# Re-hosting of the deferred adaLN weight loads among the weight chunks of the plan

A Trainium2 kernel in raw Bass, reviewed for correctness before it was run.

## The reference

~~~python
import math
import jax, jax.numpy as jnp
from jax import lax
import numpy as np
D_MODEL = 1024
BATCH = 1
SEQ = 128
DEPTH = 2
DEC_BATCH = 1
DEC_SEQ = 512
PAST_LEN = 128
GRID_W = 64
N_BRANCH = 4
BRANCH_W = 256
CONV_W = 3
GQA_HEADS = 4
GQA_KV_HEADS = 2
GQA_GROUP = GQA_HEADS // GQA_KV_HEADS
GQA_HEAD_DIM = 64
RET_HEADS = 4
RET_KEY_DIM = 64
RET_VAL_DIM = 64
RET_CHUNK = 128
DIFF_HEADS = 4
DIFF_HEAD_DIM = 32
Q_BLOCK = 128
ROPE_THETA = 10000.0
EPS = 1e-6
GQA_Q_W = GQA_HEADS * GQA_HEAD_DIM
GQA_KV_W = GQA_KV_HEADS * GQA_HEAD_DIM
RET_QK_W = RET_HEADS * RET_KEY_DIM
RET_V_W = RET_HEADS * RET_VAL_DIM
DIFF_QK_W = DIFF_HEADS * 2 * DIFF_HEAD_DIM
DIFF_V_W = DIFF_HEADS * 2 * DIFF_HEAD_DIM
IN_WIDTHS = (
    BRANCH_W, BRANCH_W, BRANCH_W, BRANCH_W,
    GQA_Q_W, GQA_KV_W, GQA_KV_W, BRANCH_W,
    RET_QK_W, RET_QK_W, RET_V_W, BRANCH_W,
    DIFF_QK_W, DIFF_QK_W, DIFF_V_W, BRANCH_W,
)
IN_W = sum(IN_WIDTHS)
kernel_name = "hybrid_prefix_diffusion_step"
def split_points():
    return [int(s) for s in np.cumsum(IN_WIDTHS)[:-1]]
def rms_norm(x, gain=None):
    xf = x.astype(jnp.float32)
    y = xf * lax.rsqrt(jnp.mean(xf * xf, axis=-1, keepdims=True) + EPS)
    if gain is not None:
        y = y * gain.astype(jnp.float32)
    return y.astype(x.dtype)
def axial_rope_tables(n_tokens, head_dim):
    rows = n_tokens // GRID_W
    row = jnp.repeat(jnp.arange(rows, dtype=jnp.float32), GRID_W)
    col = jnp.tile(jnp.arange(GRID_W, dtype=jnp.float32), rows)
    n_axis = head_dim // 4
    inv_freq = ROPE_THETA ** (-jnp.arange(n_axis, dtype=jnp.float32) / n_axis)
    ang = jnp.concatenate([row[:, None] * inv_freq, col[:, None] * inv_freq], axis=-1)
    return jnp.cos(ang), jnp.sin(ang)
def apply_rope(x, cos, sin):
    half = x.shape[-1] // 2
    shape = (1, x.shape[1]) + (1,) * (x.ndim - 3) + (half,)
    cos = cos.reshape(shape).astype(x.dtype)
    sin = sin.reshape(shape).astype(x.dtype)
    x1, x2 = x[..., :half], x[..., half:]
    return jnp.concatenate([x1 * cos - x2 * sin, x1 * sin + x2 * cos], axis=-1)
def map_query_blocks(fn, q):
    B, T = q.shape[:2]
    nb = T // Q_BLOCK
    qb = jnp.moveaxis(q.reshape((B, nb, Q_BLOCK) + q.shape[2:]), 1, 0)
    out = lax.map(fn, qb)
    return jnp.moveaxis(out, 0, 1).reshape((B, T) + out.shape[3:])
def gqa_attention(q, k, v):
    scale = GQA_HEAD_DIM ** -0.5
    def block(qb):
        s = jnp.einsum("bqhgd,bshd->bhgqs", qb, k).astype(jnp.float32) * scale
        p = jax.nn.softmax(s, axis=-1).astype(v.dtype)
        return jnp.einsum("bhgqs,bshd->bqhgd", p, v)
    return map_query_blocks(block, q)
def diff_attention(q, k, v, lam):
    scale = DIFF_HEAD_DIM ** -0.5
    def block(qb):
        s = jnp.einsum("bqhcd,bshcd->bhcqs", qb, k).astype(jnp.float32) * scale
        p = jax.nn.softmax(s, axis=-1)
        a = (p[:, :, 0] - lam * p[:, :, 1]).astype(v.dtype)
        return jnp.einsum("bhqs,bshe->bqhe", a, v)
    return map_query_blocks(block, q)
def short_conv_mixer(b_gate, c_gate, u, conv_w):
    g = c_gate * u
    gp = jnp.pad(g, ((0, 0), (1, 1), (0, 0)))
    y = gp[:, :-2] * conv_w[0] + gp[:, 1:-1] * conv_w[1] + gp[:, 2:] * conv_w[2]
    return b_gate * y
def retention_chunkwise(q, k, v, log_gamma, s0):
    B, T, H, _ = q.shape
    dv = v.shape[-1]
    n_chunks = T // RET_CHUNK
    pos = jnp.arange(RET_CHUNK, dtype=jnp.float32)
    lg = log_gamma.astype(jnp.float32)
    rel = pos[:, None] - pos[None, :]
    decay_mask = jnp.where(rel >= 0, jnp.exp(lg[:, None, None] * jnp.maximum(rel, 0.0)), 0.0)
    q_decay = jnp.exp(lg[None, :] * (pos[:, None] + 1.0))
    k_decay = jnp.exp(lg[None, :] * (RET_CHUNK - 1.0 - pos[:, None]))
    chunk_decay = jnp.exp(lg * RET_CHUNK)
    def to_chunks(a):
        a = a.astype(jnp.float32)
        return jnp.moveaxis(a.reshape(B, n_chunks, RET_CHUNK, H, a.shape[-1]), 1, 0)
    def step(S, blk):
        qc, kc, vc = blk
        scores = jnp.einsum("bihd,bjhd->bhij", qc, kc) * decay_mask
        o = jnp.einsum("bhij,bjhe->bihe", scores, vc)
        o = o + jnp.einsum("bihd,bhde->bihe", qc, S) * q_decay[None, :, :, None]
        S = S * chunk_decay[None, :, None, None] + jnp.einsum(
            "bjhd,bjhe->bhde", kc * k_decay[None, :, :, None], vc)
        return S, o
    s_final, o = lax.scan(step, s0.astype(jnp.float32), (to_chunks(q), to_chunks(k), to_chunks(v)))
    o = jnp.moveaxis(o, 0, 1).reshape(B, T, H, dv)
    return o, s_final
def mixer_sublayer(h, p, lambda_init, rope_gqa, rope_diff, cached):
    latent = cached is not None
    B, T, _ = h.shape
    z = h @ p["w_in"]
    (a_bg, a_cg, a_in, a_gate, g_q, g_k, g_v, g_gate,
     r_q, r_k, r_v, r_gate, d_q, d_k, d_v, d_gate) = jnp.split(z, split_points(), axis=-1)
    y_a = short_conv_mixer(a_bg, a_cg, a_in, p["conv_w"])
    gq = rms_norm(g_q.reshape(B, T, GQA_KV_HEADS, GQA_GROUP, GQA_HEAD_DIM), p["gqa_q_gain"])
    gk = rms_norm(g_k.reshape(B, T, GQA_KV_HEADS, GQA_HEAD_DIM), p["gqa_k_gain"])
    gv = g_v.reshape(B, T, GQA_KV_HEADS, GQA_HEAD_DIM)
    if latent:
        gq = apply_rope(gq, *rope_gqa)
        gk_all = jnp.concatenate([cached[0].astype(gk.dtype), apply_rope(gk, *rope_gqa)], axis=1)
        gv_all = jnp.concatenate([cached[1].astype(gv.dtype), gv], axis=1)
    else:
        gk_all, gv_all = gk, gv
    y_b = gqa_attention(gq, gk_all, gv_all).reshape(B, T, GQA_Q_W)
    rq = r_q.reshape(B, T, RET_HEADS, RET_KEY_DIM)
    rk = r_k.reshape(B, T, RET_HEADS, RET_KEY_DIM) * (RET_KEY_DIM ** -0.5)
    rv = r_v.reshape(B, T, RET_HEADS, RET_VAL_DIM)
    log_g = jax.nn.log_sigmoid(p["ret_decay"].astype(jnp.float32))
    if latent:
        s_fwd, s_bwd = cached[4][:, 0], cached[4][:, 1]
    else:
        s_fwd = s_bwd = jnp.zeros((B, RET_HEADS, RET_KEY_DIM, RET_VAL_DIM), jnp.float32)
    o_f, sf_new = retention_chunkwise(rq, rk, rv, log_g[0], s_fwd)
    o_b, sb_new = retention_chunkwise(jnp.flip(rq, 1), jnp.flip(rk, 1), jnp.flip(rv, 1), log_g[1], s_bwd)
    o_r = (o_f + jnp.flip(o_b, 1)).astype(h.dtype)
    y_c = rms_norm(o_r).reshape(B, T, RET_V_W)
    dq = d_q.reshape(B, T, DIFF_HEADS, 2, DIFF_HEAD_DIM)
    dk = d_k.reshape(B, T, DIFF_HEADS, 2, DIFF_HEAD_DIM)
    dv = d_v.reshape(B, T, DIFF_HEADS, 2 * DIFF_HEAD_DIM)
    lam_p = p["diff_lambda"].astype(jnp.float32)
    lam = jnp.exp(jnp.sum(lam_p[0] * lam_p[1])) - jnp.exp(jnp.sum(lam_p[2] * lam_p[3])) + lambda_init
    if latent:
        dq = apply_rope(dq, *rope_diff)
        dk_all = jnp.concatenate([cached[2].astype(dk.dtype), apply_rope(dk, *rope_diff)], axis=1)
        dv_all = jnp.concatenate([cached[3].astype(dv.dtype), dv], axis=1)
    else:
        dk_all, dv_all = dk, dv
    o_d = diff_attention(dq, dk_all, dv_all, lam)
    y_d = (rms_norm(o_d, p["diff_norm_gain"]) * (1.0 - lambda_init)).reshape(B, T, DIFF_V_W)
    branches = (y_a * jax.nn.silu(a_gate), y_b * jax.nn.silu(g_gate),
                y_c * jax.nn.silu(r_gate), y_d * jax.nn.silu(d_gate))
    gates = jax.nn.sigmoid(h @ p["w_mgate"])
    merged = None
    for i, y in enumerate(branches):
        term = gates[..., i * D_MODEL:(i + 1) * D_MODEL] * (y @ p["w_branch"][i])
        merged = term if merged is None else merged + term
    out = merged @ p["w_out"]
    if latent:
        return out, None
    ret_state = jnp.stack([sf_new, sb_new], axis=1).astype(h.dtype)
    return out, (gk, gv, dk, dv, ret_state)
def adaln_params(cond, w_ada_l, b_ada_l):
    mod = jax.nn.silu(cond) @ w_ada_l + b_ada_l
    return jnp.split(mod, 3, axis=-1)
def setup_inputs(seed: int = 0) -> dict:
    key = jax.random.key(seed)
    ks = jax.random.split(key, 24)
    f32 = jnp.float32
    def nrm(k, shape, s):
        return s * jax.random.normal(k, shape, f32)
    ret_logit = jnp.log(2.0 ** (5.0 + jnp.arange(RET_HEADS, dtype=f32)) - 1.0)
    return {
        "x_prompt": nrm(ks[0], (BATCH, SEQ, D_MODEL), 1.0),
        "x_sample": nrm(ks[1], (DEC_BATCH, DEC_SEQ, D_MODEL), 1.0),
        "cache_gqa_k": nrm(ks[2], (DEC_BATCH, DEPTH, PAST_LEN, GQA_KV_HEADS, GQA_HEAD_DIM), 1.0),
        "cache_gqa_v": nrm(ks[3], (DEC_BATCH, DEPTH, PAST_LEN, GQA_KV_HEADS, GQA_HEAD_DIM), 1.0),
        "cache_diff_k": nrm(ks[4], (DEC_BATCH, DEPTH, PAST_LEN, DIFF_HEADS, 2, DIFF_HEAD_DIM), 1.0),
        "cache_diff_v": nrm(ks[5], (DEC_BATCH, DEPTH, PAST_LEN, DIFF_HEADS, 2 * DIFF_HEAD_DIM), 1.0),
        "state_ret": nrm(ks[6], (DEC_BATCH, DEPTH, 2, RET_HEADS, RET_KEY_DIM, RET_VAL_DIM), 0.5),
        "c": nrm(ks[7], (DEC_BATCH, D_MODEL), 1.0),
        "c_ctx": nrm(ks[8], (D_MODEL,), 1.0),
        "w_ada": nrm(ks[9], (DEPTH, D_MODEL, 3 * D_MODEL), 0.3 * D_MODEL ** -0.5),
        "b_ada": nrm(ks[10], (DEPTH, 3 * D_MODEL), 0.01),
        "norm_gain": 1.0 + nrm(ks[11], (DEPTH, D_MODEL), 0.05),
        "w_in": nrm(ks[12], (DEPTH, D_MODEL, IN_W), D_MODEL ** -0.5),
        "conv_w": nrm(ks[13], (DEPTH, CONV_W, BRANCH_W), CONV_W ** -0.5),
        "gqa_q_gain": 1.0 + nrm(ks[14], (DEPTH, GQA_HEAD_DIM), 0.05),
        "gqa_k_gain": 1.0 + nrm(ks[15], (DEPTH, GQA_HEAD_DIM), 0.05),
        "ret_decay": ret_logit + nrm(ks[16], (DEPTH, 2, RET_HEADS), 0.1),
        "diff_lambda": nrm(ks[17], (DEPTH, 4, DIFF_HEAD_DIM), 0.1),
        "diff_norm_gain": 1.0 + nrm(ks[18], (DEPTH, 2 * DIFF_HEAD_DIM), 0.05),
        "w_branch": nrm(ks[19], (DEPTH, N_BRANCH, BRANCH_W, D_MODEL), BRANCH_W ** -0.5),
        "w_mgate": nrm(ks[20], (DEPTH, D_MODEL, N_BRANCH * D_MODEL), D_MODEL ** -0.5),
        "w_out": nrm(ks[21], (DEPTH, D_MODEL, D_MODEL), D_MODEL ** -0.5),
        "final_gain": 1.0 + nrm(ks[22], (D_MODEL,), 0.05),
    }
def reference(x_prompt, x_sample, cache_gqa_k, cache_gqa_v, cache_diff_k, cache_diff_v, state_ret,
              c, c_ctx, w_ada, b_ada, norm_gain, w_in, conv_w, gqa_q_gain, gqa_k_gain, ret_decay,
              diff_lambda, diff_norm_gain, w_branch, w_mgate, w_out, final_gain):
    n_lat = x_sample.shape[1]
    rope_gqa = axial_rope_tables(n_lat, GQA_HEAD_DIM)
    rope_diff = axial_rope_tables(n_lat, DIFF_HEAD_DIM)
    xp, xs = x_prompt, x_sample
    ctx_lists = ([], [], [], [], [])
    for l in range(DEPTH):
        p = dict(w_in=w_in[l], conv_w=conv_w[l], gqa_q_gain=gqa_q_gain[l], gqa_k_gain=gqa_k_gain[l],
                 ret_decay=ret_decay[l], diff_lambda=diff_lambda[l], diff_norm_gain=diff_norm_gain[l],
                 w_branch=w_branch[l], w_mgate=w_mgate[l], w_out=w_out[l])
        lambda_init = 0.8 - 0.6 * math.exp(-0.3 * l)
        shift, scale, gate = adaln_params(c_ctx, w_ada[l], b_ada[l])
        h = rms_norm(xp, norm_gain[l]) * (1.0 + scale) + shift
        out, ctx_tensors = mixer_sublayer(h, p, lambda_init, None, None, None)
        xp = xp + gate * out
        for lst, t in zip(ctx_lists, ctx_tensors):
            lst.append(t)
        shift, scale, gate = adaln_params(c, w_ada[l], b_ada[l])
        h = rms_norm(xs, norm_gain[l]) * (1.0 + scale[:, None]) + shift[:, None]
        cached = (cache_gqa_k[:, l], cache_gqa_v[:, l], cache_diff_k[:, l], cache_diff_v[:, l], state_ret[:, l])
        out, _ = mixer_sublayer(h, p, lambda_init, rope_gqa, rope_diff, cached)
        xs = xs + gate[:, None] * out
    y_prompt = rms_norm(xp, final_gain)
    y_sample = rms_norm(xs, final_gain)
    new_cache_gqa_k = jnp.stack(ctx_lists[0], axis=1)
    new_cache_gqa_v = jnp.stack(ctx_lists[1], axis=1)
    new_cache_diff_k = jnp.stack(ctx_lists[2], axis=1)
    new_cache_diff_v = jnp.stack(ctx_lists[3], axis=1)
    new_state_ret = jnp.stack(ctx_lists[4], axis=1)
    return (y_prompt, y_sample, new_cache_gqa_k, new_cache_gqa_v, new_cache_diff_k, new_cache_diff_v, new_state_ret)
_drawn_inputs = setup_inputs
def setup_inputs(seed=0):
    import zlib
    import numpy as np
    out = dict(_drawn_inputs(seed))
    spreads = {}
    factors = {'cache_gqa_k': 8.0,
     'cache_gqa_v': 8.0,
     'cache_diff_k': 4.314,
     'cache_diff_v': 3.764,
     'state_ret': 4.413,
     'gqa_q_gain': 8.0,
     'diff_lambda': 25.537,
     'diff_norm_gain': 8.0}
    for name, (base, spread) in spreads.items():
        noise = np.random.default_rng([zlib.crc32(name.encode()), seed]).standard_normal(out[name].shape)
        drawn = base * np.exp(spread * noise) if base else spread * noise
        out[name] = __import__('jax').numpy.asarray(drawn.astype(out[name].dtype))
    for name, factor in factors.items():
        out[name] = (out[name] * factor).astype(out[name].dtype)
    return out
~~~

## The kernel before

This version passed the check below.

Parts that the change does not touch are left out, as marked.

~~~python
import math
from contextlib import ExitStack
import concourse.bass as bass
import concourse.mybir as mybir
from concourse.alu_op_type import AluOpType as ALU
ACT = mybir.ActivationFunctionType
AX = mybir.AxisListType
F32 = mybir.dt.float32
F32R = mybir.dt.float32r
P = 128
DM = 1024
KT = DM // P
DEPTH = 2
NT = 5
TOK = NT * P
HALF = TOK // 2
GRID_W = 64
RAW = 2
EARLY = 6
EARLY_SLOTS = [2, 3, 4, 5, 1]
CW = 256
WARM_ADA, WARM_TURN = 1, 2
WK = KT + 2
EPS = 1e-6
KEYS = 5 * P
CTX_KEYS = 5
O_SCALE = 2.0 ** -30
LAMBDA_INIT = [0.8 - 0.6 * math.exp(-0.3 * l) for l in range(DEPTH)]
A_BG, A_CG, A_IN, A_GATE = 0, 256, 512, 768
B_Q, B_KV, B_GATE = 1024, 1280, 1536
C_Q, C_K, C_V, C_GATE = 1792, 2048, 2304, 2560
D_Q, D_K, D_V, D_GATE = 2816, 3072, 3328, 3584
R_GAIN, R_BADA, R_CONV, R_CTX, R_C, R_END = 0, 16, 64, 76, 84, 92
C_ID, C_ONE, C_RF, C_GF, C_RB, C_GB, C_POS, C_HALF, C_END = 0, 128, 256, 384, 512, 640, 768, 772, 780
ROPE_B, ROPE_D = 4 * 2 * 64, 4 * 2 * 32
class Step:
    def __init__(self, kind, l=0, br="", t=0, h=0, n=0, kt=0, what="", part=0, comps=(), src="", col=0, branch=None,
                 c=0, blk=0, half=0, j=0, pi=0, dest="", b=0, k=0, q=0, of=None):
        self.of = of
        self.kind, self.l, self.br, self.t, self.h, self.n, self.kt = kind, l, br, t, h, n, kt
        self.what, self.part, self.comps, self.src, self.col, self.branch = what, part, comps, src, col, branch
        self.c, self.blk, self.half, self.j, self.pi, self.dest, self.b, self.k, self.q = c, blk, half, j, pi, dest, b, k, q
def spread(main, side):
# ... lines 44 to 63 left out
def query_groups(l, br):
# ... lines 65 to 67 left out
    for t in range(NT):
        for h in range(4):
# ... lines 70 to 84 left out
            rows.append((e + 1, 10, [Step("comb", l=l, br=br, t=t, h=h)]))
            e += 2 if br == "B" or t == 0 else 3
            rows.append((e, 2, [Step("pt", l=l, br=br, t=t, h=h)]))
            if h == 3 and (br == "B" or t == 0):
                rows.append((e + 1, 1, [Step("pv", l=l, br=br, t=t, h=h, comps=[0, 1])]))
            elif h % 2 and br == "D" and t > 0:
# ... lines 91 to 116 left out
def make_plan():
    plan = []
    n_chunk = [0]
    def chunk(l, src, col, branch=None):
        c = Step("load", l=l, n=n_chunk[0], src=src, col=col, branch=branch)
        n_chunk[0] += 1
        return c
    def pieces(c):
        return [Step("split", l=c.l, n=c.n, part=i, of=c) for i in range(4 if c.branch is None else 5)]
    order = [0, 4, 1, 5, 2, 6, 3, 7]
    early = [Step("asplit", l=0, c=c, q=1) for c in order]
    later = [(l, g, kh) for l, g in ((0, 4), (0, 5), (1, 0), (1, 1), (1, 2), (1, 3), (1, 4), (1, 5)) for kh in range(2)]
    for l in range(DEPTH):
        phases = []
        def ysplits(br):
            return [Step("ysplit", l=l, br=br, half=h) for h in range(2)]
        def tok(src, col, dest):
            c = chunk(l, src, col)
            return c, [[Step("ztok", l=l, n=c.n, t=t, dest=dest)] for t in range(NT)]
        def wide(src, ca, cb, lone):
            if src == "w_out" and n_chunk[0] % 2:
                ca, cb = cb, ca
            (a, name_a), (b, name_b) = ca, cb
            a, b = chunk(l, src, a), chunk(l, src, b)
            kind = "out" if src == "w_out" else "ztok"
            names = [name_a, name_b] if a.n % 2 == 0 else [name_b, name_a]
            one = lambda c, name: [Step(kind, l=l, n=c.n, t=lone, dest=name, q=c.col // CW if kind == "out" else 0)]
            two = [[Step(kind, l=l, n=a.n, j=b.n, pi=1, t=t, dest=name_a, what=names, q=min(a.col, b.col) // CW if kind == "out" else 0)]
                   for t in range(NT) if t != lone]
            out = []
# ... lines 147 to 149 left out
            return out
        def feat(col, dest):
            c = chunk(l, "w_in", col)
            return c, [[Step("zfeat", l=l, n=c.n, blk=b, half=h, dest=dest)] for b in range(2) for h in range(2)]
        def gates(i, pi, q):
            c = chunk(l, "w_mgate", i * DM + q * CW, branch=i)
            return c, [[Step("gate", l=l, n=c.n, blk=b, half=h),
                        Step("branch", l=l, n=c.n, blk=b, half=h, j=2 * q + b, pi=pi)]
                       for b in range(2) for h in range(2)]
        p1 = wide("w_in", (D_K, "dk"), (D_Q, "dq"), 0) if l else [tok("w_in", D_K, "dk"), tok("w_in", D_Q, "dq")]
        pa = [feat(A_CG, "cg"), feat(A_IN, "in")]
        p2 = [tok("w_in", D_V, "dv"), feat(D_GATE, "gate"), feat(A_GATE, "agate"), feat(A_BG, "bg")]
        p3 = [gates(0, 0, q) for q in range(4)]
        p4 = wide("w_in", (B_KV, "bkv"), (B_Q, "bq"), 4)
        p4b = [feat(B_GATE, "gate")]
        p5 = [gates(3, 1, q) for q in range(4)]
        p6 = wide("w_in", (C_K, "ck"), (C_Q, "cq"), 0)
        p6b = [tok("w_in", C_V, "cv"), feat(C_GATE, "gate")]
        p7 = [gates(1, 2, q) for q in range(4)]
        p8 = [gates(2, 3, q) for q in range(4)]
        p9 = wide("w_out", (0, ""), (CW, ""), 0) + wide("w_out", (2 * CW, ""), (3 * CW, ""), 4)
        def units(ch):
            out = []
# ... lines 173 to 178 left out
            k, q = units(two[:1]), units(two[1:])
            k[0][0], q[0] = ("chunk", ck, 1, 1), q[0][1:]
            q[9] = [("chunk", cq, 1, 1)] + q[9]
            kt, qt = ([sum(x[3 * t:3 * t + 3], []) for t in range(NT)] for x in (k, q))
            out = [kt[0]]
            for t in range(NT - 1):
                out += [kt[t + 1], qt[t]]
            return out + [qt[NT - 1]]
        body = []
        flat = lambda groups: [s for g in groups for s in g]
        if l == 0:
            def quarter(j):
                return [Step("adat", l=0, c=order[2 * j + 1]), *[Step("warm", part=WARM_TURN - (j < 3))] * (j > 1), Step("scales", l=0, part=j), Step("hquarter", l=0, part=j)]
            for i, c in enumerate(order):
                body += [early[i]]
                body += [Step("hstat", l=0, t=i - 1)] * (i in (1, 2)) + [Step("xscale", l=0, t=i - 2)] * (i in (2, 3))
                body += [Step("hturn", l=0, t=0)] * (i == 3)
                if i % 2:
                    body += [Step("adat", l=0, c=order[i - 1])]
                elif i:
                    body += quarter(i // 2 - 1)
                body += [Step("hearly", l=0, t=1)] * (i == 4)
                body += [Step("ada", l=0, c=c, of=early[i])] + [Step("warm", part=WARM_ADA)] * (i in (5, 6))
            first = pieces(p1[0][0])
            for piece in first:
                piece.k = 1
            body += [p1[0][0]] + [Step("xfirst", l=0, t=2)] + first[:2] + quarter(3) + first[2:]
            second = Step("hturn", l=0, t=1, part=1)
            body += [Step("lowpart", of=piece) for piece in first[:2]] + [second] + [Step("lowpart", of=piece) for piece in first[2:]]
            body += [Step("hround", l=0, t=1, of=second), Step("hstat", l=0, t=2), Step("xscale", l=0, t=2)]
        if l == 0:
            for i, unit in enumerate(pair(p1)):
                body += unit + [Step("xfirst", l=0, t=t) for t in (3, 4)] * (i == 0)
                if i in (1, 3, 5):
                    t = 2 + i // 2
                    body += [Step("hturn", l=l, t=t)] + [Step("hstat", l=l, t=t + 1), Step("xscale", l=l, t=t + 1)] * (t + 1 < NT)
        else:
            plan[plan.index("next")] = ("chunk", p1[0][0][1], 0, 0, "now")
            p1[0] = p1[0][1:]
            for i in range(NT + 1):
                body += flat(p1[3 * i:3 * i + 3])
                if i < 3:
                    body += [Step("xscale", l=l, t=4)] * (i == 1) + [Step("hturn", l=l, t=2 + i)]
        body += [Step("decays", part=0)] * (l == 0)
        u = units(pa)
        for t in range(1, NT):
            u[2 * t - 1] = u[2 * t - 1] + [Step("vec", l=l, br="D", t=t, part=1)]
        if l == 0:
            u[4] = u[4] + [Step("decays", part=1)]
            for i in range(4 * DEPTH):
                u[8 + 2 * i] = u[8 + 2 * i] + [Step("mask", l=i // 4, h=i % 4)]
        body += flat(u[:3]) + spread(u[3:], key_groups(l, "D"))
        m = units(p2) + units(p3)
        bg = 15 + 2 * 12
        for i in range(6):
            m[1 + 2 * i] = m[1 + 2 * i] + [Step("conv", l=l, b=i // 3, part=i % 3)]
        for b in range(2):
            m[bg + 2 + 2 * b] = m[bg + 2 + 2 * b] + [Step("conv", l=l, b=b, part=3)]
        m[bg + 11] = m[bg + 11] + [Step("convend", l=l, b=b, half=h) for h in range(2) for b in range(2)] + ysplits("A")
        body += spread(m, query_groups(l, "D"))
        p4[0] = p4[0] + ysplits("D")
        for t in range(NT + 1):
            body += flat(p4[3 * t:3 * t + 3])
            body += [Step("vec", l=l, br="B", t=i, part=p) for i, p in (((t - 2, 1), (t - 1, 0)) if t < NT - 1 else ((2, 1), (3, 0)) if t == NT else ()) if i >= 0]
        m = units(p4b) + units(p5)
        m[0] = [("chunk", p4b[0][0], 1, 1)] + m[0][1:]
        for i, t, part in ((0, NT - 2, 1), (1, NT - 1, 0), (5, NT - 1, 1)):
            m[i] = m[i] + [Step("vec", l=l, br="B", t=t, part=part)]
        body += flat(m[:12]) + spread(m[12:], key_groups(l, "B") + query_groups(l, "B"))
        u = p6 + units(p6b)
        u[0] = u[0] + ysplits("B")
        body += flat(u[:33])
        body += spread(u[33:] + units(p7), retention_groups(l))
        u = units(p8)
        u[0] = ysplits("C") + [Step("gate_out", l=l)] + u[0]
        for t in range(NT):
            u[2 + 7 * t] = u[2 + 7 * t] + [Step("xload", l=l, t=t)]
        for c in range(2):
            u[36 + 4 * c] = u[36 + 4 * c] + [Step("gate_in", l=l, c=c)]
        for t in range(2):
            u[45 + t] = u[45 + t] + [Step("msplit", l=l, t=t)]
        body += flat(u)
        u = p9
        outs = [u[3 * i + 2][0] for i in range(2 * NT + 2)]
        for i, s in enumerate(outs):
            at = 3 * (i + (i <= NT + 1)) + 2
            u[at] = u[at] + [Step("square", l=l, t=s.t, q=s.q, of=s)]
        for t in (2, 3, 4):
            u[3 * (t - 2) + 2] = u[3 * (t - 2) + 2] + [Step("msplit", l=l, t=t)]
        if l + 1 < DEPTH:
            ahead, u[33] = u[33][0], u[33][1:]
            u[32] = [u[32][0], ("chunk", ahead[1], 0, 0, "now")] + u[32][1:]
            early = Step("hturn", l=1, t=1, part=1)
            u[35] = [u[35][0], Step("hround", l=1, t=1, of=early), "next"] + u[35][1:]
        u, last = flat(u[:21]), u[21:]
        body += u
        for t in range(NT):
            turned = l + 1 < DEPTH and t >= 2
            body += [Step("xscale", l=l + 1, t=0)] * (turned and t == 2)
            body += flat(last[3 * t:3 * t + 3])
            body += [Step("xscale", l=l + 1, t=t - 1)] * turned + [Step("hturn", l=l + 1, t=0)] * (turned and t == 2) + [early] * (turned and t == 3)
            if l + 1 < DEPTH:
                body += [Step("scales", l=l + 1)] * (t == 0) + [Step("hstat", l=l + 1, t=t)]
                body += [Step("xout", l=l, t=t)]
            else:
                body += [Step("ynorm", l=l, t=t - 1, part=0)] * (t > 0)
                body += [Step("ynorm", l=l, t=t - 1, part=1)] * (0 < t < NT - 1) + [Step("ystat", l=l, t=t)]
                body += [Step("ynorm", l=l, t=i, part=p) for i, p in ((t - 1, 1), (t, 0), (t, 1))] * (t == NT - 1)
        plan += body
    chunks = [e[1] for e in plan if isinstance(e, tuple)]
    nxt = {c.n: d for c, d in zip(chunks, chunks[1:])}
    out, due, passes = [], [], 0
    for e in plan:
        if isinstance(e, tuple):
            _, c, delay, gap, *now = e
            host = (c.src == "w_in" and c.col in (B_GATE, C_V, C_GATE)) or c.branch in (1, 2) or \
                (c.src == "w_out" and c.col == CW)
            if later and host:
                l, a, kh = later.pop(0)
                load = Step("asplit", l=l, c=a, half=kh)
                due.append((passes + delay + 1, load))
                due += [(passes + 7 + 1 * i, Step("adav", l=l, c=a, half=kh, part=i, of=load)) for i in range(4)]
                due += [(passes + 13 + i, Step("adas", l=l, c=a, half=i)) for i in range(2 * kh)]
            if c.n in nxt:
                if now:
                    group = pieces(nxt[c.n])
                    for piece in group:
                        piece.k = 1
                    out += [nxt[c.n]] + group + [Step("lowpart", of=piece) for piece in group]
                    continue
                due.append((passes + delay, nxt[c.n]))
                for i, piece in enumerate(pieces(nxt[c.n])):
                    piece.k = 1
                    at = passes + delay + int(gap * i)
                    due += [(at, piece), (at + 1 * (delay > 1), Step("lowpart", of=piece))]
            continue
        out.append(e)
        if e.kind == "pass":
            passes += 1
            out += [s for at, s in due if at == passes]
            due = [(at, s) for at, s in due if at > passes]
    assert not later and not due
    return number(out)
def number(plan):
    n = dict.fromkeys(("big", "big_act", "out", "bk", "tg", "tp", "hturn", "to", "sc", "maps", "exps", "rscore",
                       "adat", "adav", "adas", "pieces", "raw", "pow", "es", "head", "comb", "cat", "hstat", "ysplit", "msplit", "mod",
                       "square", "qturn", "kdecay", "qdecay", "ada", "asplit", "vec", "bkd"), 0)
    raw_total = [0] * EARLY
    chunk_used, first_piece = {}, {}
    pieces_of, es_turn, head_to, qslot_sc, last_big = {}, {}, {}, {}, {}
    raws, comb_of, v_tiles, z_tiles = {}, {}, {}, {}
    for s in plan:
        k = s.kind
        s.before = dict(n)
        if k in ("load", "asplit"):
            s.slot = EARLY_SLOTS[n["asplit"] % 5] if s.q == 1 else n["raw"] % RAW
            s.last = raws.get(s.slot)
            raws[s.slot] = s
            raw_total[s.slot] += 0 if k == "load" and s.n == 0 else 32 if k == "load" and s.branch is not None else 16
            s.raw_target = raw_total[s.slot]
            n["raw"] += s.q != 1
            if k == "asplit":
                s.a = n["asplit"]
                n["asplit"] += 1
        if k == "split":
            s.rows = (2 * s.part, 2 * s.part + 2)
            s.used = chunk_used.get(s.n - 2)
            n["pieces"] += 1
            s.of.last_piece = s.piece = n["pieces"]
            if s.part == 0:
                first_piece[s.n] = n["pieces"] - 1
            pieces_of[s.n] = n["pieces"]
        if k == "adav":
            n["adav"] += 2
            s.of.last_use = n["adav"]
        if k == "adas":
            n["adas"] += 1
            s.sc_exp, s.sc_sm = n["exps"], n["rscore"]
        if k == "ada":
            s.a = n["ada"]
            n["ada"] += 1
            assert s.of.a == s.a
        if k in ("ztok", "zfeat", "gate", "out"):
            s.big = n["big"]
            s.bank = s.big % 2
            s.pieces = pieces_of[s.n]
            new = s.j if s.pi and k in ("ztok", "out") else s.n
            s.pieces = pieces_of[new]
            s.first = s.n not in chunk_used
            s.piece0 = first_piece[new] if new not in chunk_used else None
            s.bank_free = last_big.get(s.bank)
            n["big"] += 1
            chunk_used[s.n] = (n["big"], chunk_used.get(s.n, (0, 0))[1])
            if s.pi and k in ("ztok", "out"):
                chunk_used[s.j] = (n["big"], 0)
            if k == "out":
                n["out"] += 1
                last_big[s.bank] = ("out", n["out"])
            else:
                n["big_act"] += 1
                for dest in s.what if k == "ztok" and s.pi else [s.dest]:
                    if k == "ztok" and dest in ("dk", "dq", "bkv", "bq"):
                        z_tiles[(s.l, "D" if dest[0] == "d" else "B", s.t)] = n["big_act"]
                if k == "ztok" and s.dest in ("dv", "bkv"):
                    v_tiles[(s.l, "D" if s.dest == "dv" else "B", s.t)] = n["big_act"]
                last_big[s.bank] = ("act", n["big_act"])
        if k in ("branch", "ada"):
            s.bk_evac, s.bk_tg = n["bkd"], n["mod"]
            if k == "branch":
                s.bk = n["bk"]
                s.pieces = pieces_of[s.n]
                n["bk"] += 1
                chunk_used[s.n] = (chunk_used[s.n][0], n["bk"])
            if k == "branch" and s.pi == 0:
                n["mod"] = n["tg"]
            else:
                n["bkd"] += 1
        if k == "gate" or (k == "zfeat" and s.dest in ("gate", "agate")):
            s.tg = n["tg"]
            n["tg"] += 1
        if k == "branch":
            s.tg = n["tg"] - 1
            if s.pi == 0:
                n["mod"] = n["tg"]
        if k in ("turn", "pt", "hturn", "rturn") and not (k == "turn" and s.br == "B" and s.what == "q"):
            s.tp = n["tp"]
            s.tp_h = n["hturn"]
            n["tp"] += 1
        if k == "hturn":
            s.of = s
            n["hturn"] += 1
        if k in ("pv", "oturn", "yturn", "delta", "rout", "adat") or (k == "turn" and s.br == "B" and s.what == "q"):
            s.to = n["to"]
            n["to"] += 1
        if k in ("map", "rscore"):
# ... lines 414 to 416 left out
            if k == "map":
# ... lines 418 to 423 left out
                s.e_at = [(s.es + c) % (4 if s.br == "D" else 2) for c in range(len(s.comps))]
                assert all(at in es_turn for at in s.e_at) or s.l == 0 and s.br == "D" and s.t == 0
                s.e_free = [es_turn.pop(at, 0) for at in s.e_at]
            else:
# ... lines 428 to 467 left out
        if k in ("hstat", "onorm", "ystat", "vec"):
            if k in ("hstat", "ystat") or (k in ("onorm", "vec") and s.part == 0):
                n["pow"] += 1
            s.pow = n["pow"]
# ... lines 472 to 507 left out
def build(nc, t_in, t_out, x_mid, gate_rows):
    plan = make_plan()
    ctx = ExitStack()
    with ctx:
        def sb(name, shape, dt=F32):
            return ctx.enter_context(nc.sbuf_tensor(name, shape, dt))
        def bank(name, cols=512):
            return ctx.enter_context(nc.psum_tensor(name, [P, cols], F32))
        def sem(name):
            return ctx.enter_context(nc.semaphore(name))
        h_hi = sb("h_hi", [P, KT, TOK], F32R)
        h_lo = sb("h_lo", [P, KT, TOK], F32R)
        w_raw = sb("w_raw", [P, RAW, WK, CW])
        w_hi = sb("w_hi", [P, 2, WK, CW], F32R)
        w_lo = sb("w_lo", [P, 2, WK, CW], F32R)
        merged = sb("merged", [P, KT, TOK])
        za = sb("za", [P, NT, 512])
# ... lines 525 to 527 left out
        ada_sum = nc.alloc_sbuf_tensor_at("ada_sum", [P, 2, 512], F32, offset=k_at + 4 * 6 * P * 4)
        early_raw = nc.alloc_sbuf_tensor_at("early_raw", [P, 3, KT, CW], F32, offset=k_at)
        q_stack = sb("q_stack", [P, 2, 4, P], F32R)
        work = sb("work", [P, 4 * TOK + 2 * TOK + 1024])
# ... lines 532 to 536 left out
        rb = sb("rb", [P, 512])
        ada_rows = sb("ada_rows", [P, CW])
        o_s = sb("o_s", [P, 2, 256])
        cst = sb("cst", [P, 256])
# ... lines 541 to 566 left out
        E, PT, CAT = 0, 4 * TOK, 6 * TOK
# ... lines 568 to 575 left out
        def raw_slot(i):
            return w_raw[:, i, 0:KT, :] if i < RAW else early_raw[:, i - RAW, :, :] if i < 5 else mflat[:, 0:KT * CW].rearrange("p (k n) -> p k n", k=KT)
        def ada_half(s):
            return raw_slot(s.slot).rearrange("p (a b) n -> p a (b n)", b=2)
# ... lines 580 to 597 left out
        G = [bank("G0"), bank("G1")]
        BK = bank("BK")
        S = bank("S", 1024)
        TP = bank("TP", 1024)
        TO = bank("TO")
# ... lines 603 to 647 left out
        def raw_chunk(s):
            w = t_in["w_ada" if s.kind == "asplit" else s.src][s.l]
            col = s.c * CW if s.kind == "asplit" else s.col
            return w[:, col:col + CW].rearrange("(k p) c -> p k c", p=P)
        block = ctx.enter_context(nc.Block())
        @block.sync
        def _(sp):
# ... lines 655 to 661 left out
            for s in plan:
                if s.kind in ("load", "asplit"):
# ... lines 664 to 677 left out
                    sp.dma_start(raw_slot(s.slot), raw_chunk(s)).then_inc(raw_in[s.slot], 16)
                    if s.kind == "load" and s.branch is not None:
                        q = (s.col % DM)
                        sp.dma_start(w_raw[:, s.slot, KT:WK, :],
                                     t_in["w_branch"][s.l, s.branch][:, q:q + CW].rearrange("(k p) c -> p k c", p=P)
                                     ).then_inc(raw_in[s.slot], 16)
                if s.kind == "xfirst":
# ... lines 685 to 701 left out
        def _(pool):
# ... lines 703 to 777 left out
            pool.wait_ge(cache_out, 16 * 6 * DEPTH)
        def kv_view(br, what, src):
            if br == "D":
                c = catb.rearrange("p (m a b d) -> p m a b d", m=8, a=2, b=2)
                if what == "k":
                    x = src.rearrange("p (m d) -> p m d", m=8).unsqueeze(2).broadcast_to([P, 8, 2, 32])
                    return x, c[:, :, 0, :, :], c[:, :, 1, :, :]
                c = catb[:, 0:512].rearrange("p (m a b d) -> p m a b d", m=4, a=2, b=2)
                x = src.rearrange("p (m d) -> p m d", m=4).unsqueeze(2).broadcast_to([P, 4, 2, 32])
                return x, c[:, :, :, 0, :], c[:, :, :, 1, :]
            if what == "k":
                c = catb[:, 0:512].rearrange("p (g w r d) -> p g w r d", g=2, w=2, r=2)
                x = src[:, 0:P].rearrange("p (g d) -> p g d", g=2).unsqueeze(2).broadcast_to([P, 2, 2, 64])
                return x, c[:, :, 0, :, :], c[:, :, 1, :, :]
            c = catb[:, 0:512].rearrange("p (h w d) -> p h w d", h=4, w=2)
            return src.rearrange("p (h d) -> p h d", h=4), c[:, :, 0, :], c[:, :, 1, :]
        def cat_source(s):
            if s.what == "k":
# ... lines 796 to 806 left out
        A_SLOT = {"bg": 0, "cg": 2, "in": 4, "agate": 6}
        @block.scalar
        def _(act):
# ... lines 810 to 816 left out
            for s in plan:
# ... lines 818 to 853 left out
                elif k == "square":
                    act.wait_ge(x_added, s.of.before["out"] + 1)
                    act.wait_ge(yl_done, s.before["ysplit"])
                    act.wait_ge(sq_done, NT + s.before["square"])
                    width = CW * (1 + s.of.pi)
                    nc.scalar.activation(gflat[:, 0:width], x_res[s.t][:, s.q * CW:s.q * CW + width], ACT.Square,
                                         accum_out=qsum[:, s.t, s.q:s.q + 1]).then_inc(sq_done, 1)
                elif k == "hquarter":
# ... lines 862 to 874 left out
                elif k == "hturn" and (s.l, s.t) != (0, 0):
# ... lines 876 to 887 left out
                    ins.then_inc(tp_evac, 1)
                if k == "hround" or k == "hturn" and (s.l, s.t) != (0, 0) and s.part == 0:
                    done = s.l * NT + s.t
                    act.wait_ge(tp_evac, s.of.tp + 1)
# ... lines 892 to 896 left out
                if k in ("ztok", "zfeat", "gate"):
# ... lines 898 to 908 left out
                    if k == "zfeat" and s.dest == "gate":
                        act.wait_ge(yl_done, s.before["ysplit"])
                    if k == "gate" or s.dest in ("gate", "agate"):
                        if s.tg >= 2:
                            act.wait_ge(tg_used, s.tg - 1)
                    act.wait_ge(big_done, s.big + 1)
                    if k == "ztok":
                        t = s.t
                        dests = s.what if s.pi else [s.dest]
                        for i, dest in enumerate(dests):
                            z = g[:, CW * i:CW * i + CW]
                            if dest == "bkv":
                                nc.scalar.activation(za[:, t, 256:384], z[:, 0:P], ACT.Copy)
# ... lines 922 to 965 left out
                elif k == "map":
# ... lines 967 to 971 left out
                    for i, c in enumerate(s.comps):
                        if s.e_free[i]:
                            act.wait_ge(tp_done, s.e_free[i])
                        col = (s.es + i) % 8
                        if s.t == 0:
                            src, dst = S[:, 512 * i:512 * i + P], e_slot(s.e_at[i])[:, 0:P]
                        else:
                            src = S[:, :].rearrange("p (a n) -> p a n", a=2)[:, :, 0:HALF]
                            dst = e_slot(s.e_at[i]).rearrange("p (a n) -> p a n", a=2)
                        nc.scalar.activation(dst, src, ACT.Exp, bias=neg_max[:, col:col + 1],
                                             accum_out=e_sum[:, col:col + 1]).then_inc(exp_done, 1)
                elif k == "pt":
                    n = P if s.t == 0 else TOK
# ... lines 985 to 1006 left out
        def _(dve):
# ... lines 1008 to 1013 left out
            V = nc.vector
            def ask_rstd(s, src, m, width, scratch, eps=EPS):
                after(V.tensor_tensor(scratch, src, src, ALU.mult))
                dve.wait_ge(pow_done, s.pow - 1)
                after(V.tensor_reduce(msq[:, 0:m], scratch, AX.X, ALU.add))
# ... lines 1019 to 1031 left out
            for s in plan:
# ... lines 1033 to 1062 left out
                if k == "ada":
                    dve.wait_ge(ada_used, s.a + 1)
                    dve.wait_ge(to_done, s.before["to"])
                    V.tensor_copy(ada_rows[:, :], BK[:, 0:CW]).then_inc(bk_evac, 1)
                elif k == "adat":
                    dve.wait_ge(to_done, s.to + 1)
# ... lines 1069 to 1133 left out
                elif k == "hturn" and (s.l, s.t) != (0, 0):
# ... lines 1135 to 1145 left out
                    ins.then_inc(h_half, 1)
                if k == "hround" or k == "hturn" and (s.l, s.t) != (0, 0) and s.part == 0:
                    done = s.l * NT + s.t
                    dve.wait_ge(hh_done, done + 1)
                    V.tensor_tensor(h_lo[:, :, s.t * P:(s.t + 1) * P], hf[s.t % 2].rearrange("p (k n) -> p k n", k=KT),
                                    h_hi[:, :, s.t * P:(s.t + 1) * P].bitcast(F32), ALU.subtract).then_inc(hl_done, 1)
                if k == "zfeat" and s.dest in ("gate", "agate"):
# ... lines 1153 to 1155 left out
                    V.scalar_tensor_tensor(out=dst, in0=tg[:, s.tg % 2, :], scalar=1.0, in1=dst, op0=ALU.add,
                                           op1=ALU.mult).then_inc(tg_used, 1)
                elif k == "branch":
                    half = slice(s.half * HALF, (s.half + 1) * HALF)
                    dve.wait_ge(bk_done, s.bk + 1)
# ... lines 1161 to 1231 left out
                elif k == "map":
                    dve.wait_ge(sc_done, s.sc + 1)
                    col, n = s.es % 8, len(s.comps)
                    if s.t == 0:
                        V.tensor_reduce(neg_max[:, col:col + n], S[:, :].rearrange("p (a n) -> p a n", a=2)[:, 0:n, 0:P], AX.X, ALU.max,
                                        negate=True).then_inc(max_ready, 1)
                    else:
                        V.tensor_reduce(neg_max[:, col:col + 1], S[:, :].rearrange("p (a n) -> p a n", a=2)[:, :, 0:HALF], AX.XY, ALU.max,
                                        negate=True).then_inc(max_ready, 1)
                elif k == "comb":
                    col, n = s.es % 8, P if s.t == 0 else TOK
                    inv = e_inv[:, s.t % 2, s.h, :]
                    dve.wait_ge(exp_done, s.exps)
                    if s.br == "B":
                        after(V.reciprocal(inv[:, 0:1], e_sum[:, col:col + 1]))
                        V.tensor_scalar(e_slot(s.e_at[0])[:, 0:n], e_slot(s.e_at[0])[:, 0:n], inv[:, 0:1], None, ALU.mult).then_inc(comb_done, 1)
                        continue
                    r = ratio[:, s.h:s.h + 1]
                    after(V.reciprocal(inv, e_sum[:, col:col + 2]))
                    after(V.scalar_tensor_tensor(out=r, in0=e_sum[:, col:col + 1], scalar=inv[:, 1:2],
                                                 in1=neg_lam[:, s.l:s.l + 1], op0=ALU.mult, op1=ALU.mult))
                    V.scalar_tensor_tensor(out=e_slot(s.e_at[0])[:, 0:n], in0=e_slot(s.e_at[1])[:, 0:n], scalar=r, in1=e_slot(s.e_at[0])[:, 0:n],
# ... lines 1254 to 1301 left out
                elif k == "delta":
                    dve.wait_ge(tp_done, s.before["tp"])
                    dve.wait_ge(to_done, s.to + 1)
                    src = TO[:, 0:256].rearrange("p (h n) -> p h n", h=4)
                    if s.t == 0:
                        V.tensor_copy(ctx_state, src).then_inc(to_evac, 1)
                    else:
                        c = s.t - 1
                        todo = ([(0, 64, c + 1)] if c < 3 else []) + ([(64, 128, c - 1)] if c > 0 else [])
                        for a, b, to in todo:
                            ins = V.tensor_copy(states[a:b, to, :, :], src[a:b, :, :])
                        ins.then_inc(to_evac, 1)
                elif k == "scan":
# ... lines 1315 to 1343 left out
                elif k == "out":
# ... lines 1345 to 1347 left out
                    if s.before["out"] >= 2:
                        dve.wait_ge(x_added, s.before["out"] - 1)
                    width = CW * (1 + s.pi)
                    half = slice(s.q * CW, s.q * CW + width)
                    tmp = (ra, rb)[s.big % 2][:, 0:width]
                    V.tensor_tensor(tmp, G[s.bank][:, 0:width], gate_bc[:, 0 if s.t == 0 else 1, half], ALU.mult).then_inc(out_evac, 1)
# ... lines 1354 to 1367 left out
        def _(pe):
# ... lines 1369 to 1377 left out
            for s in plan:
                k = s.kind
                if k in ("pass", "ztok", "zfeat", "gate", "out"):
# ... lines 1381 to 1390 left out
                    else:
                        pe.wait_ge(hl_done, NT * (s.l + 1))
                    pe.wait_ge(hi_done, s.pieces if s.piece0 is None or i else s.piece0 + 1)
                    w = s.n % 2
                    token = s.kind in ("ztok", "out")
# ... lines 1396 to 1406 left out
                    for kt in range(KT):
# ... lines 1408 to 1412 left out
                        elif token:
                            ins = mm(g[:, 0:CW], a[:, kt, t], b[:, w, kt, :], start=first, stop=last)
                        else:
                            ins = mm(g[:, 0:HALF], a[:, w, kt, c], b[:, kt, half], start=first, stop=last)
                    if i == 2:
                        ins.then_inc(big_done, 1)
                if k == "branch":
                    if s.bk_evac:
                        pe.wait_ge(bk_evac, s.bk_evac)
# ... lines 1422 to 1432 left out
                if k == "warm":
                    for _ in range(s.part):
                        mm(G[1][:, 0:CW], ident, cst[:, :], start=True, stop=True)
                if k == "ada":
                    if s.bk_evac:
# ... lines 1438 to 1442 left out
                    for kt in range(KT):
                        r = 32 * (kt % 4)
                        ins = mm(BK[r:r + 32, 0:CW], cond_w[:, 2 * kt:2 * kt + 32], raw[:, kt, :], start=kt < 4, stop=kt >= 4, tile_position=(0, r))
                    ins.then_inc(ada_used, 1)
                elif k == "adat":
# ... lines 1448 to 1550 left out
                elif k == "rturn":
                    tp_free(s)
                    pe.wait_ge(qdec_done, NT * s.l + s.t + 1)
                    for i in range(8):
                        src = catb[:, i * P:(i + 1) * P] if i < 4 else za[:, s.t, (i - 4) * P:(i - 3) * P]
                        ins = nc.tensor.transpose(TP[:, i * P:(i + 1) * P], src, ident)
                    ins.then_inc(tp_done, 1)
                elif k == "rscore":
# ... lines 1559 to 1585 left out
INS = ["x_prompt", "x_sample", "cache_gqa_k", "cache_gqa_v", "cache_diff_k", "cache_diff_v", "state_ret", "c", "c_ctx",
       "w_ada", "b_ada", "norm_gain", "w_in", "conv_w", "gqa_q_gain", "gqa_k_gain", "ret_decay", "diff_lambda",
       "diff_norm_gain", "w_branch", "w_mgate", "w_out", "final_gain"]
OUTS = [("y_prompt", (1, P, DM)), ("y_sample", (1, 4 * P, DM)), ("gqa_k", (1, DEPTH, P, 2, 64)), ("gqa_v", (1, DEPTH, P, 2, 64)),
# ... lines 1590 to 1610 left out
def kernel(**inputs):
# ... lines 1612 to 1617 left out
    t_in = {n: nc.dram_tensor("in_" + n, a.shape, F32, kind="ExternalInput").ap() for n, a in arrays.items()}
    t_out = {n: nc.dram_tensor("out_" + n, shape, F32, kind="ExternalOutput").ap() for n, shape in OUTS}
    x_mid = nc.dram_tensor("x_mid", (NT * P, DM), F32, kind="Internal").ap()
    gate_rows = nc.dram_tensor("gate_rows", (DEPTH, 2, DM), F32, kind="Internal").ap()
# ... lines 1622 to 1625 left out
~~~

## The change

The adaLN weights that are not needed at the start (layer 0's gate, and all of layer 1's shift, scale and gate) are loaded in sixteen half-chunks. Each rides behind a chosen "host" weight chunk in the pass schedule. The change takes the first ride off the `B_GATE` chunk and gives it to the second gate chunk of branch 3, which falls later inside the attention-B phase. The number of rides per layer is meant to stay the same, while the extra load, its vector work and its sums move to a better place.

~~~diff
--- before.py
+++ after.py
@@ -290,9 +290,9 @@
     out, due, passes = [], [], 0
     for e in plan:
         if isinstance(e, tuple):
             _, c, delay, gap, *now = e
-            host = (c.src == "w_in" and c.col in (B_GATE, C_V, C_GATE)) or c.branch in (1, 2) or \
+            host = (c.src == "w_in" and c.col in (C_V, C_GATE)) or (c.branch == 3 and c.col == CW) or c.branch in (1, 2) or \
                 (c.src == "w_out" and c.col == CW)
             if later and host:
                 l, a, kh = later.pop(0)
                 load = Step("asplit", l=l, c=a, half=kh)
~~~

## The check

The check is the build for the chip, then a run in the instruction-level simulator with its race detector on. The run must end, and the outputs must be finite and agree with the reference within bounds. The ways it can end:

A. it passes
B. a data race: two accesses to the same memory (SBUF, PSUM or DRAM) that nothing orders, a PSUM bank conflict among them
C. a semaphore race: a wait that different increments can meet, or an increment or clear that is not ordered with a wait and can change what the wait sees
D. deadlock or hang: instructions wait on each other for ever, whether the build finds the cycle, the simulator stops, or the run times out
E. NaN or inf turns up in an output or on the way
F. wrong values: finite, but they differ from the reference by more than the check allows
G. a read of memory that was never written or still holds another tile's data, or an access out of bounds
H. the build refuses the kernel: no space, an operand or instruction that the hardware rules do not allow, or a check of the builder such as low-precision accumulation
I. the chip stops the program with an error

## The review, before the run

**What the change touches.** Only the predicate `host` in `make_plan` changes. It decides when each entry of `later` becomes an `asplit` load, four `adav` steps and, for the second K half, two `adas` steps. Semaphore targets are renumbered by `number(out)` from the new order, so the main risk is the order of data, not stale counts.

**Does the new term ever match?** The new term is `(c.branch == 3 and c.col == CW)`. A gate chunk is made by `chunk(l, "w_mgate", i * DM + q * CW, branch=i)`. For branch 3 the columns are 3072, 3328, 3584 and 3840, and `CW` is 256. The comparison is never true, because `col` is the absolute column in `w_mgate`. The load code confirms this: it recovers the local column with `q = (s.col % DM)`. So the edit removes the `B_GATE` host and adds none.

**Counts.**
- Before, a layer had `B_GATE`, `C_V` and `C_GATE` (3), branches 1 and 2 (8) and the `w_out` chunk at `CW` (1), making 12 hosts.
- Layer 0 therefore served exactly 12 of the 16 halves: (0,4), (0,5), (1,0), (1,1), (1,2), (1,3), two each.
- After, layer 0 has 11 hosts. The half (1,3) kh=0 rides on `w_out`, and (1,3) kh=1 waits for layer 1's `C_V`.
- The remaining halves of (1,4) and (1,5) go to layer 1's `C_GATE` and the first three branch-1 chunks. `assert not later and not due` should still hold.

**Who needs (1,3).** Each entry covers 512 of the 3072 modulation columns, so (1,3) is columns 1536..2047, the scale for features 512..1023 of layer 1. The two `adas` steps are issued only with kh=1 (`for i in range(2 * kh)`). The consumer is `[Step("scales", l=l + 1)] * (t == 0)`, placed after eight `w_out` steps of layer 0.

The old timing fitted. A host at the start of that phase gives `adas` at passes 13 and 14, and `scales` follows pass 16. Now that sum is made in layer 1's retention phase, after `scales` and after all five `hturn` steps of layer 1 have used the result.

**What that does.** Layer 1's `scales` reads modulation columns that nothing has yet produced for this layer. The allocation is not shown. `gate_rows` is `(DEPTH, 2, DM)`, `R_BADA` holds 48 columns and `neg_lam` is indexed by layer, so per-layer storage is likely. The columns would then be unwritten SBUF, which the simulator fills with NaN, and the NaN enters `h_hi`/`h_lo` for `kt` 4..7 and every projection of layer 1. If the storage is shared between layers, layer 0's scale is used and the values are finite but wrong. If `scales` waits on a fixed count of sums, it waits for increments that come only later in the plan, and the run hangs.

**Second damage.** The partial sum of (1,3) kh=0 must now live in `ada_sum` across layer 1's D phase. `ada_sum` is placed by offset inside the key area, so it may be overwritten there. This comes after the first failure.

**Checked and found safe.**
- Raw slots: `s.last` and `raw_total` follow the new order.
- Spacing of pairs: with a kh=1 host at P, sums come at P+13 and P+14. The next host 8 passes later starts `adav` at P+15, so `ada_sum` is not reused early between adjacent gate hosts.
- Layer 0's gate: (0,4) and (0,5) now ride on `C_V`, `C_GATE` and the first two branch-1 chunks, well before `gate_out` in the branch-2 phase.
- Layer 1's gate: finished during branch 1, before its `gate_out`.
- Shapes, dtypes and PSUM banks are unchanged.

**Least trusted place.** The `c.col == CW` test for branch 3, and through it layer 1's `scales`. Passing would need (1,3) to be unused, which the reference excludes.

Chances: A 3%, B 4%, C 2%, D 15%, E 37%, F 18%, G 16%, H 4%, I 1%.

Forecast: E.

## The result

The version read memory that it had not written, or went out of bounds.

~~~text
RuntimeError: Attempt to read data for sbuf tensor mod (id: 34) accessed memory that's partially uninitialized
~~~

## The repair

A later version passed the same check. Against the failing version:

~~~diff
--- before.py
+++ after.py
@@ -285,19 +285,19 @@
                 body += [Step("ynorm", l=l, t=t - 1, part=1)] * (0 < t < NT - 1) + [Step("ystat", l=l, t=t)]
                 body += [Step("ynorm", l=l, t=i, part=p) for i, p in ((t - 1, 1), (t, 0), (t, 1))] * (t == NT - 1)
         plan += body
     chunks = [e[1] for e in plan if isinstance(e, tuple)]
     nxt = {c.n: d for c, d in zip(chunks, chunks[1:])}
     out, due, passes = [], [], 0
     for e in plan:
         if isinstance(e, tuple):
             _, c, delay, gap, *now = e
-            host = (c.src == "w_in" and c.col in (C_V, C_GATE)) or (c.branch == 3 and c.col == CW) or c.branch in (1, 2) or \
+            host = (c.src == "w_in" and c.col in (C_V, C_GATE)) or (c.branch == 3 and c.col % DM == CW) or c.branch in (1, 2) or \
                 (c.src == "w_out" and c.col == CW)
             if later and host:
                 l, a, kh = later.pop(0)
                 load = Step("asplit", l=l, c=a, half=kh)
                 due.append((passes + delay + 1, load))
                 due += [(passes + 7 + 1 * i, Step("adav", l=l, c=a, half=kh, part=i, of=load)) for i in range(4)]
                 due += [(passes + 13 + i, Step("adas", l=l, c=a, half=i)) for i in range(2 * kh)]
             if c.n in nxt:
                 if now:
~~~

## Why

**The fault.** The change moves one ride from the `B_GATE` chunk to a branch-3 gate chunk, but the new test can never be true. Gate chunks are made by `chunk(l, "w_mgate", i * DM + q * CW, branch=i)`. With `i` = 3, `DM` = 1024 and `CW` = 256, the columns are 3072, 3328, 3584 and 3840. The test `c.branch == 3 and c.col == CW` asks for 256. One host is removed and none is added.

**The arithmetic.** Before the change a layer had `B_GATE`, `C_V`, `C_GATE`, four chunks of branch 1, four of branch 2 and one `w_out` chunk. That is 12 hosts. The first twelve entries of `later` are both halves of (0,4), (0,5), (1,0), (1,1), (1,2) and (1,3), so everything up to layer 1's scale was loaded inside layer 0.

With 11 hosts, layer 0's rides run as follows:

- `C_V` and `C_GATE` take (0,4).
- Branch 1 takes (0,5) and (1,0).
- Branch 2 takes (1,1) and (1,2).
- The `w_out` chunk takes only (1,3) with `kh` 0.

The half (1,3) with `kh` 1 waits for layer 1's `C_V`.

The line `due += [(passes + 13 + i, Step("adas", l=l, c=a, half=i)) for i in range(2 * kh)]` emits sums only for `kh` 1. So no `adas` step for (1,3) exists in layer 0.

`ada_half` views a raw slot as 4 row blocks by 512 columns, so entry 3 is modulation columns 1536 to 2047. By the reference's three-way split, these are the scale of features 512 to 1023.

**How the message comes about.** `[Step("scales", l=l + 1)] * (t == 0)` stands in layer 0's `w_out` phase, far ahead of layer 1's `C_V`. `scales` needs layer 1's scale, of which the second half has not been produced. The simulator stops at a read of `mod`, which it calls "partially uninitialized". "Partially" fits: by the plan order the sums of (1,0), (1,1) and (1,2) stand ahead of `scales` and those of (1,3) do not.

`number(out)` renumbers every target from the new order and `assert not later and not due` still holds, because layer 1 has enough hosts to drain the list. Nothing at build time objects.

**The repair.** It changes one term, to `c.col % DM == CW`. 3328 % 1024 is 256, so branch 3's second chunk hosts a ride, once per layer. Layer 0 has 12 hosts again. (1,3) with `kh` 1 again rides on layer 0's `w_out` chunk, where it rode before the change. This cures the fault, because the missing sums are now planned ahead of the reader. The rest of the predicate is unchanged and has no part in it, and neither does any other line.

**What is not settled.** The message does not name the reading instruction. The bodies of `scales` and `adas`, the allocation of `mod` and its indexing are left out. That the reader is layer 1's `scales` is inferred from the plan order and from the fact that (0,4) and (0,5) still finish before layer 0's `gate_out`. The possible overwriting of `ada_sum` by layer 1's key data, raised in the review, was never reached and is not run.

## On a chip

The harm would be real on a chip, where no such check is in the code: layer 1 would be modulated with whatever bytes `mod` then held for scale columns 1536 to 2047, and layer 1 and the final outputs would be wrong unless those bytes happened to hold the right values. This rests on the plan order in the code; no chip run is shown.

## The review in hindsight

The review named the cause exactly but chose another letter. The deciding step was to put numbers into the new term: branch 3's columns are 3072 to 3840, so "The comparison is never true". It then counted 12 hosts down to 11 and found that (1,3) with `kh` 1 slips past `scales`.

The step that went wrong is "The columns would then be unwritten SBUF, which the simulator fills with NaN, and the NaN enters `h_hi`/`h_lo`". It took for granted that the read would be let through and that a NaN would be the first thing seen. The simulator stopped at the read of `mod` itself.

Where an instruction's own operand covers bytes that nothing has written, the read comes before any arithmetic on it. The review's words "unwritten SBUF" already described case G, which it gave 16% against 37% for E.

It was right to prefer per-layer storage over shared storage. The allocation of `mod` is left out, so that could only be inferred from neighbours such as `gate_rows`. The message agrees, since storage already filled by layer 0's scale would not have been uninitialised.

## What to carry to other kernels

When a predicate selects items by a coordinate, evaluate it on the real values of every kind it names. Here one expression compares `col` with constants that carry no branch offset for `w_in` and `w_out`, while for `w_mgate` the column carries a branch offset of `i * DM`. Where work is dealt from a queue to hosts, count the hosts before each consumer's deadline. An assertion that the queue is empty at the end does not show that any entry came in time.
